# A change to a kernel

A Trainium2 kernel in raw Bass. Each change is traced through the code before it is run; then its result is given, and at the end why.

## The inputs

From the reference program:

~~~python
D_MODEL = 1024
BATCH = 1
SEQ = 512
DEPTH = 1
CHUNK = 64
EPS = 1e-6
SSD_WIDTH = D_MODEL // 2
SSD_HEAD_DIM = 64
SSD_HEADS = SSD_WIDTH // SSD_HEAD_DIM
SSD_GROUPS = 2
SSD_HEADS_PER_GROUP = SSD_HEADS // SSD_GROUPS
SSD_STATE = 128
CONV_WIDTH = 4
SSD_CONV_CH = SSD_WIDTH + 2 * SSD_GROUPS * SSD_STATE
DIFF_WIDTH = D_MODEL - SSD_WIDTH
DIFF_HEADS = 4
DIFF_VDIM = DIFF_WIDTH // DIFF_HEADS
DIFF_QKDIM = DIFF_VDIM // 2
ROPE_DIM = DIFF_QKDIM // 4
ROPE_THETA = 500000.0
Q_BLOCK = 128
QK_COLS = DIFF_HEADS * 2 * DIFF_QKDIM
SPLITS = (SSD_WIDTH,
          SSD_WIDTH + SSD_CONV_CH,
          SSD_WIDTH + SSD_CONV_CH + SSD_HEADS,
          SSD_WIDTH + SSD_CONV_CH + SSD_HEADS + QK_COLS,
          SSD_WIDTH + SSD_CONV_CH + SSD_HEADS + 2 * QK_COLS)
IN_COLS = SPLITS[-1] + DIFF_WIDTH
MIX_WIDTH = SSD_WIDTH + DIFF_WIDTH
PEER_HEADS = 8
N_KEYS = 128
N_EXPERTS = N_KEYS * N_KEYS
PEER_KEY_DIM = 256
PEER_HALF = PEER_KEY_DIM // 2
PEER_TOPK = 16
def setup_inputs(seed: int = 0) -> dict:
    key = jax.random.key(seed)
    ks = jax.random.split(key, 24)
    f32 = jnp.float32
    nrm = lambda k, shape, sc: jax.random.normal(k, shape, f32) * sc
    L = DEPTH
    dt0 = jnp.exp(jax.random.uniform(ks[5], (L, SSD_HEADS), f32) * (math.log(0.1) - math.log(0.001)) + math.log(0.001))
    return {
        'x': nrm(ks[0], (BATCH, SEQ, D_MODEL), 1.0),
        'mix_norm_w': 1.0 + nrm(ks[1], (L, D_MODEL), 0.05),
        'w_in': nrm(ks[2], (L, D_MODEL, IN_COLS), D_MODEL ** -0.5),
        'conv_w': nrm(ks[3], (L, CONV_WIDTH, SSD_CONV_CH), CONV_WIDTH ** -0.5),
        'conv_b': nrm(ks[4], (L, SSD_CONV_CH), 0.02),
        'dt_bias': dt0 + jnp.log(-jnp.expm1(-dt0)),
        'a_log': jnp.log(jax.random.uniform(ks[6], (L, SSD_HEADS), f32, 1.0, 16.0)),
        'd_skip': 1.0 + nrm(ks[7], (L, SSD_HEADS), 0.1),
        'ssd_norm_w': 1.0 + nrm(ks[8], (L, SSD_WIDTH), 0.05),
        'q_norm_w': 1.0 + nrm(ks[9], (L, DIFF_QKDIM), 0.05),
        'k_norm_w': 1.0 + nrm(ks[10], (L, DIFF_QKDIM), 0.05),
        'lambda_q1': nrm(ks[11], (L, DIFF_QKDIM), 0.1),
        'lambda_k1': nrm(ks[12], (L, DIFF_QKDIM), 0.1),
        'lambda_q2': nrm(ks[13], (L, DIFF_QKDIM), 0.1),
        'lambda_k2': nrm(ks[14], (L, DIFF_QKDIM), 0.1),
        'subln_w': 1.0 + nrm(ks[15], (L, DIFF_VDIM), 0.05),
        'w_out': nrm(ks[16], (L, MIX_WIDTH, D_MODEL), MIX_WIDTH ** -0.5),
        'ffn_norm_w': 1.0 + nrm(ks[17], (L, D_MODEL), 0.05),
        'peer_w_q': nrm(ks[18], (L, D_MODEL, PEER_HEADS * PEER_KEY_DIM), D_MODEL ** -0.5),
        'peer_sub_keys': nrm(ks[19], (L, PEER_HEADS, 2, N_KEYS, PEER_HALF), PEER_HALF ** -0.5),
        'peer_u': nrm(ks[20], (L, N_EXPERTS, D_MODEL), D_MODEL ** -0.5),
        'peer_v': nrm(ks[21], (L, N_EXPERTS, D_MODEL), 0.5),
    }
def setup_inputs(seed=0):
    import zlib
    import numpy as np
    out = dict(_drawn_inputs(seed))
    spreads = {}
    factors = {}
    for name, (base, spread) in spreads.items():
        noise = np.random.default_rng([zlib.crc32(name.encode()), seed]).standard_normal(out[name].shape)
        drawn = base * np.exp(spread * noise) if base else spread * noise
        out[name] = __import__('jax').numpy.asarray(drawn.astype(out[name].dtype))
    for name, factor in factors.items():
        out[name] = (out[name] * factor).astype(out[name].dtype)
    return out
~~~

## The kernel

This version passes the check below. Parts that the changes do not touch are left out, as marked.

~~~python
import math
import numpy as np
import concourse.bass as bass
from concourse import mybir
from contextlib import ExitStack
# ... lines 6 to 11 stand in the diff
P = 128
SEQ, DM = 512, 1024
NB = SEQ // P
KC = DM // P
HALF = 512
SSDW, HD, NH, NG, NST = 512, 64, 8, 2, 128
HPG = NH // NG
CONVW, CONVC = 4, 1024
CB = CONVC // P
DH, QKD, VD = 4, 64, 128
# ... lines 22 to 24 left out
PH, TOPK, NKEY, NEXP = 8, 16, 128, 128 * 128
NSLOT = PH * TOPK
NEG = -3.0e38
NHALFW = 4
RING = 5
LAG = 44
MORE = 8
HB = NB // 2
HT = HB * P
UNIT = 2 * TOPK
NUNIT = HB * NSLOT // UNIT
NTOK = 4
# ... lines 37 to 43 stand in the diff
NROW = R_L + 4 * 64
C_ID, C_IOTA, C_TRI, C_COS, C_SIN = 0, 128, 256, 384, 384 + NB * RD
NCONST = C_SIN + NB * RD
V_MIX, V_SSD, V_SUB, V_CW, V_CB = 0, 8, 12, 13, 13 + CB * CONVW
V_FIRST = V_CB + CB
# ... lines 49 to 51 left out
NCAND = sum((end - first) * n for first, end, n in COVER)
FIRST_OF = [sum((min(a, end) - first) * n for first, end, n in COVER if first < a) for a in range(TOPK)]
def bc(ap, axis, n):
    a = ap.unsqueeze(axis)
    shape = list(a.shape)
    shape[axis] = n
    return a.broadcast_to(shape)
# ... lines 59 to 76 left out
def work_order():
    on = lambda names, b: [(n, b) for n in names.split()]
# ... lines 79 to 81 left out
    def rows(m):
        out = []
        while place[0] < len(stream) and (m or stream[place[0]][0] not in ("ru", "rv")):
            item = stream[place[0]]
            m -= item[0] in ("ru", "rv")
            out.append(item)
            place[0] += 1
        return out
# ... lines 90 to 137 left out
    after = {i: many("x", 9 + i, min(10 + i, 16)) for i in range(8)}
# ... lines 139 to 149 left out
    o += on("v", 2) + on("q2", 1) + on("v", 3) + rows(2) + on("S2", 3) + many("qt", 6, 8) + on("S3", 3) + rows(1)
    at_start = many("W", 8, 9) + rows(2)
    first, second, keys, columns = pick(1)
    between = {9: [first], 10: [second], 11: [keys], 12: [columns] + rows(1)}
    after = {}
    for i in range(8, 16):
        after[i] = many("W", i + 1, min(i + 2, 16)) + (between[i] if i in between else rows({8: 3, 13: 1, 14: 3, 15: 0}[i]))
    after[15] = on("T", 2)
    after[15] += rows(2) + on("N n2", 3) + rows(2) + on("R0", 2) + on("T", 3) + rows(4) + on("R0", 3) + rows(5) + on("R1 Q", 2)
    after[15] += rows(4) + on("F", 2) + rows(1) + on("R1 Q", 3) + many("K", 4, 6) + on("F", 3) + on("U", 2) + many("K", 6, 8) + on("U", 3) + many("kc", 6, 8) + rows(7)
# ... lines 160 to 166 stand in the diff
            work += [item] + rows(4 - (n >= 13))
            if (n, q) == (13, 1):
                work += on("ws", 2)
        work += on("y", n) + rows(2) + on("yc", n) + rows(1)
# ... lines 171 to 177 stand in the diff
        o += on("gl", j) if j else []
        while w < len(work) and spent < 3.44 * (j + 1):
            o.append(work[w])
            spent += cost[work[w][0]]
            w += 1
    o += work[w:]
    g = 0
    for k, j in enumerate(range(FIRSTJ, NKEY)):
        if 0 < g < NGRP - 1:
            o += on("oh", g + 1)
        o += rows(1)
        if k >= 3:
            o += [("gm", n) for n in range(max(0, g - 3), g) if ("gm", n) not in o]
        o += on("gl", j) + on("og", g)
        g += 1
        if k == 2:
# ... lines 194 to 199 stand in the diff
    for n in range(LATE + 1, NUNIT):
        first, second, keys, columns = pick(n)
        o += rows(14) + [first] + rows(14) + [second] + rows(12) + [keys] + rows(6) + [columns] + rows(18)
    o += rows(NSLOT * 2 * HB) + many("fin", 0, 2)
    return o
def block_program(nc, x, x_t, w_in, w_dt, w_out, w_q, keys_t, u, u_t, v, rows, ffn_w, cols, consts, out, away, x_kept):
    ctx = ExitStack()
    with ctx:
        def sb(name, shape, dt=F32):
            return ctx.enter_context(nc.sbuf_tensor(name, shape, dt))
        def sem(name):
            return ctx.enter_context(nc.semaphore(name))
        X = sb("X", [P, NB, DM])
# ... lines 213 to 217 left out
        def part(n, name=None):
# ... lines 219 to 223 left out
        XBC = part(CB * (HT + CONVW - 1), "XBC").rearrange("p (c n) -> p c n", c=CB)
# ... lines 225 to 233 left out
        QT = part(DH * HT, "QT").rearrange("p (h n) -> p h n", h=DH)
# ... lines 235 to 253 left out
        SCA1 = part(4 * HALF).rearrange("p (a n) -> p a n", a=4)
# ... lines 255 to 258 left out
        ISELS = SCR[:, 1152:1664].rearrange("p (b j k) -> p b j k", b=HB, j=2)
        CONST = sb("CONST", [P, 2 * P])
        COLS = sb("COLS", [P, NCOLP])
        IDENT = CONST[:, C_ID:C_ID + P]
        IOTA = CONST[:, C_IOTA:C_IOTA + NKEY]
# ... lines 264 to 276 stand in the diff
        TOPV = SMALL[:, 32:64].rearrange("p (j k) -> p j k", j=2)
        MX = sb("MX", [P, 2, 2])
        NMX = sb("NMX", [P, 2, 2])
        SUMS = sb("SUMS", [P, DH * NB, 2])
        RS = sb("RS", [P, 3, DH])
        NSQ = sb("NSQ", [P, NB, NG + DH])
        LAM = sb("LAM", [P, 6])
# ... lines 284 to 288 left out
        WC = sb("WC", [P, 8])
        G = sb("G", [P, NB, NSLOT])
        IDX = sb("IDX", [P, HB, NSLOT], I32)
        H = sb("H", [P, 2, UNIT])
        HG = sb("HG", [P, 2, UNIT])
        KT3 = sb("KT3", [P, 4, HT])
        SQ = KT3[:, :, :].rearrange("p (b a) n -> p b (a n)", b=2)
        SC_BACK = T8[:, 1].rearrange("p c n -> p (c n)").rearrange("p (a n) -> p a n", a=4)
        def pick_space(kind):
            nh = 4 if kind == 2 else 2
            m, place = (KT3[:, :, :].rearrange("p a n -> p (a n)") if kind == 1 else SCR[:, 0:1152]), [0]
            def part(n):
                place[0] += n
                return m[:, place[0] - n:place[0]]
            oh = KT3[:, :, :].rearrange("p a n -> p (a n)") if kind == 2 else part(HALF)
            cand = oh[:, 416:416 + NCAND] if kind == 1 else part(NCAND)
            return (oh, cand, part(64 * (kind < 2)).rearrange("p (j k) -> p j k", j=2),
                    part(nh * TOPK).rearrange("p (h k) -> p h k", k=TOPK),
                    part(nh * TOPK).bitcast(U32).rearrange("p (h k) -> p h k", k=TOPK),
                    part(2 * nh * TOPK).bitcast(U32).rearrange("p (h j k) -> p h j k", j=2, k=TOPK),
                    part(5 * nh * TOPK).bitcast(U32).rearrange("p (j k) -> p j k", j=5),
# ... lines 310 to 316 stand in the diff
        def u_place(j):
            return X[:, j, :] if j in (2, 3) else STREAM[j % NS]
        BANKS = ctx.enter_context(nc.psum_tensor("BANKS", [P, 8, HALF], F32))
        PS = [BANKS[:, i, :] for i in range(8)]
        ld_x = [sem(f"ld_x{i}") for i in range(NB)]
        xw_done, sq_v, f_act = sem("xw_done"), sem("sq_v"), sem("f_act")
        ld_t, ld_cols, diag_ready, scale_full = [sem("ld_t0"), sem("ld_t1")], sem("ld_cols"), sem("diag_ready"), sem("scale_full")
        ld_t_upper, w_first, ld_t_first = sem("ld_t_upper"), sem("w_first"), sem("ld_t_first")
        ld_id, ld_par, ld_fw, ld_keys, ones_set = (sem(n) for n in ("ld_id", "ld_par", "ld_fw", "ld_keys", "ones_set"))
        w_full = [sem(f"w_full{i}") for i in range(NHALFW)]
        sq_done, rs_half, rs_done, y_ready, t_full, t_done = (sem(n) for n in (
            "sq_done", "rs_half", "rs_done", "y_ready", "t_full", "t_done"))
        proj_full, proj_free, fill_full, fill_done, conv_done, xc_done, halo_done = (sem(n) for n in (
            "proj_full", "proj_free", "fill_full", "fill_done", "conv_done", "xc_done", "halo_done"))
        dt_step, dt_act, da_ready = sem("dt_step"), sem("dt_act"), sem("da_ready")
        dab_ready, ssd_in, ssd_in_free, seg_full, seg_ready, seg_exp = (sem(n) for n in (
            "dab_ready", "ssd_in", "ssd_in_free", "seg_full", "seg_ready", "seg_exp"))
        m_ready, xdt_ready, y_full, yoff_full, st_full, y_free, st_ready, y_sq = (sem(n) for n in (
            "m_ready", "xdt_ready", "y_full", "yoff_full", "st_full", "y_free", "st_ready", "y_sq"))
        qk_ready, qk_sq = sem("qk_ready"), sem("qk_sq")
        ut_full, ut_done = sem("ut_full"), sem("ut_done")
        sc_full, mx_ready, exp_done, at_ready, att_full, att_done, pv_full, o_sq = (sem(n) for n in (
            "sc_full", "mx_ready", "exp_done", "at_ready", "att_full", "att_done", "pv_full", "o_sq"))
        yrs_half, yrs_done = sem("yrs_half"), sem("yrs_done")
        res_full, res_free = sem("res_full"), sem("res_free")
        q2_full, q2_done, ks_full, ks_done = (sem(n) for n in ("q2_full", "q2_done", "ks_full", "ks_done"))
        chosen, g_raw, g_exp, idx_ready = (sem(n) for n in ("chosen", "g_raw", "g_exp", "idx_ready"))
        ld_upper = sem("ld_upper")
        t_late, dense_keys, n_half, f_half = sem("t_late"), sem("dense_keys"), sem("n_half"), sem("f_half")
# ... lines 346 to 353 stand in the diff
        x_away, x_back, masked = sem("x_away"), sem("x_back"), sem("masked")
        dve_seq, lam_step, lam_act = sem("dve_seq"), sem("lam_step"), sem("lam_act")
        ORDER = work_order()
        nth = lambda names: {s: i for i, s in enumerate(s for s in ORDER if s[0] in names)}
        JOB = {s: n for s, n in nth(("x", "dt", "acs", "z", "q", "k", "v", "qt")).items()}
        fills = [s for s in JOB if s[0] == "x" and s[1] >= CB]
        JOB = {s: n for n, s in enumerate(s for s in JOB if s not in fills)}
        NORMS, TURNS, ROOTS = nth(("N", "F")), nth(("T",)), nth(("q1", "k1", "N"))
        SQUARES, RES = nth(("qs", "ks")), nth(("R0", "R1"))
        ROWSEQ = nth(("ru", "rv"))
        KW, JS, done = {}, {}, [0, 0]
        for step, i in ORDER:
# ... lines 366 to 378 left out
        POS = {s: i for i, s in enumerate(ORDER)}
        rows_until = lambda step: sum(s[0] in ("ru", "rv") for s in ORDER[:POS[step]])
        FIRST_V = rows_until(("gm", NGRP - 1))
        def spaces():
            in_use = {"K": RING + 3, "ST": RING + 3, "QT": RING + 4, "SEG": RING + 5, "PP": RING + 5, "V": RING + 6}
            def opened(step, name, at, guard, end):
                first = RING + at // DM if name == "XBC" else rows_until(step) + in_use[name] + 1
# ... lines 386 to 426 left out
                    j = at // HT if at // HT < FIRSTJ else FIRSTJ
                    CLOSED[j] = max(CLOSED.get(j, 0), LAST_IN[(RING + m, at)])
        def row_place(s):
            k, _, _, at, _ = PLACES[s]
# ... lines 431 to 438 stand in the diff
            return (t_done, 2 * KC + TURNS[("T", b)] + 1), (t_late, TURNS[("T", b)] + 1)
        def t_count(b):
            return 2 * TURNS[("T", b)]
        v_bank = lambda b: 1 if b == NB - 1 else 2
# ... lines 443 to 460 left out
        def _(sp):
            def load(b):
                sp.dma_start(X[:, b, :], x[b * P:(b + 1) * P, :]).then_inc(ld_x[b], 16)
# ... lines 464 to 480 left out
            sp.dma_start(ROWS, rows).then_inc(ld_par, 16)
            for n, mat in enumerate(tiles):
# ... lines 483 to 490 left out
                if n == 18:
                    sp.wait_ge(yoff_full, NB - 1)
# ... lines 493 to 496 left out
                if n in (22, 23):
                    sp.wait_ge(ut_full, 2 * NB - 2 * (n == 22))
                    part = slice((n - 22) * PH, (n - 21) * PH)
                    sp.dma_start(KEYS[:, part, :], keys_t[:, part, :]).then_inc(ld_keys if n == 22 else ld_upper, 16)
# ... lines 501 to 503 left out
            sp.wait_ge(f_act, 2 * HB)
            sp.dma_start(x_kept, X[:, HB:NB, :].rearrange("p b n -> p (b n)")).then_inc(x_away, 16)
            for j in range(NKEY):
                if j in (2, 3):
                    sp.wait_ge(x_away, 16)
# ... lines 509 to 517 left out
            for j in range(NKEY):
                if j < NS:
                    sp.wait_ge(hd_full, NKEY - (NKEY - 1 - j) % NS)
                else:
                    if j == NS:
                        sp.wait_ge(hd_full, NKEY)
                        sp.wait_ge(sc_away, 16)
                        sp.dma_start(SC_BACK[:, 1:4, :].rearrange("p a n -> p (a n)"), away).then_inc(sc_back, 16)
                    if j == 2 * NS:
                        sp.wait_ge(gb_full, NGRP)
                        sp.wait_ge(x_away, 16)
                        sp.dma_start(X[:, HB:NB, :].rearrange("p b n -> p (b n)"), x_kept).then_inc(x_back, 16)
                    sp.wait_ge(vd_full, j - NS + 1)
                sp.dma_start(STREAM[j % NS], v_j[j]).then_inc(v_in[j % NS], 16)
            def store_block(b):
                sp.wait_ge(used, ROWSEQ[("rv", (b + 1) * NSLOT - 1)] + 1)
                sp.dma_start(out[b * P:(b + 1) * P, :], X[:, b, :]).then_inc(stored, 16)
            def store_half(b, n):
                sp.wait_ge(out_ready, 2 * (b - HB) + n + 1)
                part = slice(n * HALF, (n + 1) * HALF)
                sp.dma_start(out[b * P:(b + 1) * P, part], X[:, b, part]).then_inc(stored, 16)
# ... lines 539 to 542 left out
            sp.wait_ge(stored, 16 * (HB + 2 * HB))
        @block.tensor
        def _(pe):
# ... lines 546 to 551 left out
            def transpose_block(kind, b):
                for c in range(2):
# ... lines 554 to 559 left out
                    if T_BANK(kind, b):
                        pe.wait_ge(exp_done, 16 * (b // 2 + 1))
                        bank = PS[T_BANK(kind, b) + c]
                    elif (kind, b, c) == (1, 2, 0):
                        pe.wait_ge(y_ready, y_count(1, 2))
                        bank = PS[2]
                    elif kind == 1:
                        bank = bank_01(0 if b == 2 else c, *turned(b)[c])
                    else:
                        bank = bank_01(c, ut_done, 2 * b + c + 1)
# ... lines 570 to 719 left out
            for step, i in ORDER:
# ... lines 721 to 733 left out
                elif step == "dt" and i == 0:
                    pe.wait_ge(ld_par, 48)
                    bank = next_bank()
# ... lines 737 to 745 left out
                elif step == "dt":
                    pe.wait_ge(proj_free, drained("dt", 0))
                    bank = next_bank()
# ... lines 749 to 752 left out
                elif step == "acs":
                    pe.wait_ge(da_ready, 1)
                    bank = next_bank()
# ... lines 756 to 770 left out
                elif step == "qt":
                    half, src, b = i // 4, (Q, K)[(i // 2 + i // 4) % 2], i % 2
                    pe.wait_ge(qk_ready, i + 1)
                    bank = next_bank()
# ... lines 775 to 799 left out
                elif step == "K":
# ... lines 801 to 805 left out
                    bank = bank_01(i % 2, ks_done, i + 1)
# ... lines 807 to 813 left out
                elif step == "gl":
                    if i == 0:
                        pe.wait_ge(y_ready, y_count(1, NB - 1))
# ... lines 817 to 820 left out
                    if i >= 4:
                        pe.wait_ge(ge_done, i - 3)
                        if KW[i - 4]:
                            pe.wait_ge(gw_done, WEIGHED[i - 4] + 1)
                    ub = u_place(i).rearrange("p (c i) -> p c i", i=NKEY)
# ... lines 826 to 828 left out
                    last.then_inc(hd_full, 1)
                elif step == "sel":
                    pe.wait_ge(sel_ready, i + 1)
                    for a, src in enumerate((ISELS[:, i, 0, :], ISELS[:, i, 1, :], G[:, HB + i, :])):
                        last = nc.tensor.transpose(PS[4 + 3 * i][:, a * P:(a + 1) * P], src, IDENT)
# ... lines 834 to 850 stand in the diff
                                        STREAM[j % NS][:, n * HALF:(n + 1) * HALF], start=(j == 0),
                                        stop=(j == NKEY - 1), skip_group_check=True)
            def v_products(j, t):
                for n in range(2):
                    last = v_half(j, t, n)
                return last
            pe.wait_ge(gm_done, NGRP - 2)
            pe.wait_ge(gc_done, sum(g < NGRP - 2 for g in COPIED))
# ... lines 859 to 861 left out
            pe.wait_ge(gm_done, NGRP)
            pe.wait_ge(gc_done, len(COPIED))
            for j in range(3):
                v_products(j, 1).then_inc(vd_full, 1)
            pe.wait_ge(ge_done, NKEY)
            pe.wait_ge(gw_done, len(WEIGHED))
# ... lines 868 to 880 left out
        def _(act):
# ... lines 882 to 894 left out
            for b in (2, 3):
                act.wait_ge(ld_x[b], 16)
                nc.scalar.activation(Y[:, b, :], X[:, b, :], ACT.Square, accum_out=SS[:, b:b + 1]).then_inc(sq_done, 1)
# ... lines 898 to 900 left out
            def drain_bank(dst, func=ACT.Copy, view=None, scale=1.0):
# ... lines 902 to 905 left out
                nc.scalar.activation(dst, src, func, scale=scale).then_inc(proj_free, 1)
            for step, i in ORDER:
                if step == "x":
# ... lines 909 to 914 left out
                    else:
                        act.wait_ge(halo_done, 1)
                        act.wait_ge(fill_full, i - CB + 1)
                        nc.scalar.activation(dst, PS[i % 2][:, 0:HT], ACT.Copy).then_inc(fill_done, 1)
                elif step == "cv":
                    act.wait_ge(conv_done, i + 1)
                    nc.scalar.activation(XC[:, i % CB, :], XC[:, i % CB, :], ACT.Silu,
                                         bias=COLS[:, V_CB + i % CB:V_CB + i % CB + 1]).then_inc(xc_done, 1)
                elif step == "dt" and i == 0:
                    drain_bank(DTT, view=lambda t: t[0:NH, :])
                elif step == "dt":
                    drain_bank(DT[:, :, :].rearrange("p b h -> p (b h)"), view=lambda t: t[:, 0:NB * NH])
                    act.wait_ge(dt_step, 1)
                    nc.scalar.activation(DTS[:, 1], DTS[:, 0], ACT.Exp, scale=-1.0).then_inc(dt_act, 1)
                    act.wait_ge(dt_step, 2)
                    nc.scalar.activation(DTS[:, 3], DTS[:, 2], ACT.Ln).then_inc(dt_act, 1)
                    nc.scalar.activation(AH[:, :], ROWS[:, R_ALOG:R_ALOG + NH], ACT.Exp).then_inc(dt_act, 1)
                    act.wait_ge(lam_step, 2)
                    nc.scalar.activation(LAM[:, 2:4], LAM[:, 0:2], ACT.Exp).then_inc(lam_act, 1)
                elif step == "acs":
                    drain_bank(ACS[:, :, :].rearrange("p b h -> p (b h)"), view=lambda t: t[:, 0:NB * 2 * NH])
                elif step == "ea":
                    act.wait_ge(proj_free, drained("acs", 0))
                    nc.scalar.activation(EACS[:, :, :], ACS[:, :, 0:NH], ACT.Exp).then_inc(dt_act, 1)
                    nc.scalar.activation(CD[:, :, :], ACS[:, :, NH:2 * NH], ACT.Exp).then_inc(dt_act, 1)
                    act.wait_ge(dt_step, 3)
                    nc.scalar.activation(DTE[:, :, :], DTE[:, :, :], ACT.Exp).then_inc(dt_act, 1)
# ... lines 942 to 952 left out
                elif step == "S1":
# ... lines 954 to 957 left out
                    nc.scalar.activation(XS, PS[0][:, :], ACT.Copy).then_inc(ssd_in_free, 1)
                    act.wait_ge(ssd_in, 2 * i + 2)
                    nc.scalar.activation(BM, PS[1][:, 0:NG * P], ACT.Copy).then_inc(ssd_in_free, 1)
# ... lines 961 to 982 left out
                elif step == "qt":
                    half, dst, b = i // 4, (QT, KT)[(i // 2 + i // 4) % 2], i % 2
                    at = (b if dst is QT else 2 * half + b) * P
                    drain_bank(dst[:, :, at:at + P], view=lambda t: t[:, :].rearrange("p (h n) -> p h n", n=P),
                               scale=QKD ** -0.5 if dst is QT else 1.0)
                elif step == "m":
# ... lines 989 to 993 left out
                    nc.scalar.activation(maps, CONST[0:64, 0:P].rearrange("p (j n) -> p j n", j=2), ACT.Copy,
                                         scale=0.0, bias=NEG).then_inc(masked, 1)
# ... lines 996 to 1025 left out
                elif step == "T":
                    act.wait_ge(t_full, t_count(i) + 2)
                    for k in range(4):
                        last = nc.scalar.activation(T8[:, i // 2, 4 + k, i % 2 * P:(i % 2 + 1) * P],
                                                    PS[0 if i == 2 else T_BANK(1, i) + 1][:, k * P:(k + 1) * P], ACT.Copy,
                                                    scale=WC[:, 4 + k:5 + k])
# ... lines 1032 to 1037 left out
                elif step == "U":
                    for c in range(2):
# ... lines 1040 to 1043 left out
                        else:
                            for k in range(4):
                                w = V_FFN + 4 * c + k
                                last = nc.scalar.activation(T8[:, 1, 4 * c + k, i % 2 * P:(i % 2 + 1) * P],
                                                            PS[T_BANK(2, i) + c][:, k * P:(k + 1) * P], ACT.Copy,
                                                            scale=COLS[:, w:w + 1])
                        last.then_inc(ut_done, 1)
                elif step == "F":
                    act.wait_ge(rs_half, 3 + i)
                    nc.scalar.activation(SS[:, i:i + 1], SS[:, i:i + 1], ACT.Sqrt).then_inc(rs_done, 1)
                    if i >= HB:
                        act.wait_ge(rs_done, 3 + i)
                        for c in range(2):
                            part = slice(c * HALF, (c + 1) * HALF)
                            nc.scalar.activation(Y[:, i, part], X[:, i, part], ACT.Copy, scale=SS[:, i:i + 1])\
                                .then_inc(f_act, 1)
                elif step == "W":
# ... lines 1061 to 1065 left out
                    nc.scalar.activation(Q2[:, q_at(i // (2 * PH), i % (2 * PH)), :], PS[w_bank(i)][:, 0:HT], ACT.Copy).then_inc(q2_done, 1)
# ... lines 1067 to 1078 left out
                elif step == "gl":
                    act.wait_ge(hd_full, i + 1)
                    n, bank = KW[i], PS[(i + 2) % 4]
                    if i < FIRSTJ and i in CLOSED:
                        act.wait_ge(used, CLOSED[i] + 1)
                    if n:
                        last = nc.scalar.activation(bank[:, 0:n], bank[:, 0:n], ACT.Gelu)
                    if n < HT:
                        last = nc.scalar.activation(HBUF[:, i, n:HT], bank[:, n:HT], ACT.Gelu)
                    last.then_inc(ge_done, 1)
                elif step == "gm" and JS[i] < NKEY:
                    if i == 0:
# ... lines 1091 to 1126 stand in the diff
                nc.scalar.dma_start(out[(NB - 1) * P:NB * P, part], X[:, NB - 1, part]).then_inc(stored, 16)
        @block.vector
        def _(dve):
            seq = [0]
            def link(ins):
# ... lines 1132 to 1134 left out
            tt, ts, stt = nc.vector.tensor_tensor, nc.vector.tensor_scalar, nc.vector.scalar_tensor_tensor
# ... lines 1136 to 1138 left out
            def evacuate_transposes(b):
                dve.wait_ge(t_full, t_count(b) + 1)
                src = PS[2 if b == 2 else T_BANK(1, b)][:, :].rearrange("p (i n) -> p i n", n=P)
                tt(T8[:, b // 2, 0:4, b % 2 * P:(b % 2 + 1) * P], src, bc(WC[:, 0:4], 2, P), ALU.mult).then_inc(t_done, 1)
# ... lines 1143 to 1146 left out
            for c in (0, 4):
                if c:
                    dve.wait_ge(ld_t_upper, 16)
                part = T8[:, 0, c:c + 4, :]
# ... lines 1151 to 1154 left out
            for half in range(2):
# ... lines 1156 to 1165 left out
                if half:
                    for b in range(2):
                        ts(DIAG[:, b, :], IDENT, SS[:, 2 + b:3 + b], None, ALU.mult).then_inc(diag_ready, 1)
# ... lines 1169 to 1185 left out
            stt(DTS[:, 0], dt, -1.0, dt, ALU.mult, ALU.max).then_inc(dt_step, 1)
            dve.wait_ge(dt_act, 1)
            ts(DTS[:, 2], DTS[:, 1], 1.0, None, ALU.add).then_inc(dt_step, 1)
# ... lines 1189 to 1197 left out
            stt(DA[:, :, :], DT[:, :, :], -1.0, bc(AH[:, :], 1, NB), ALU.mult, ALU.mult).then_inc(da_ready, 1)
# ... lines 1199 to 1251 left out
            def ssd_first(b):
# ... lines 1253 to 1255 left out
                tt(CBM[:, :, :], PS[1][:, NG * P:2 * NG * P].rearrange("p (g n) -> p g n", n=P),
                   bc(TRI, 1, NG), ALU.mult).then_inc(ssd_in_free, 1)
                dve.wait_ge(ssd_in_free, 3 * b + 3)
                tt(hd3(XDT), hd3(XS), bc(DT[:, b, :], 2, HD), ALU.mult).then_inc(xdt_ready, 1)
                dve.wait_ge(xdt_ready, 2 * b + 1)
                if b < NB - 1:
                    dve.wait_ge(dt_act, 6)
                    tt(hd3(XDTE), hd3(XDT), bc(DTE[:, b, :], 2, HD), ALU.mult).then_inc(xdt_ready, 1)
            def ssd_weighted(b):
                for g in range(NG):
                    dve.wait_ge(seg_exp, NG * b + g + 1)
                    m = SEG[:, g, :].rearrange("p (h n) -> p h n", n=P)
                    tt(m, m, bc(CBM[:, g, :], 1, HPG), ALU.mult).then_inc(m_ready, 1)
# ... lines 1269 to 1308 left out
            def choose(b, h):
                n = b * (PH // 2) + h // 2
                _, CAND, _, TOPS, POS, TOPI, _, _ = pick_space(kind_of(n))
# ... lines 1312 to 1325 left out
            def choice_space(n):
                b, q = n // 4, n % 4
                OH, _, ISELU, TOPS, POS, TOPI, PAB, STEP = pick_space(kind_of(n))
# ... lines 1329 to 1331 left out
                oh = OH.rearrange("p (k c) -> p k c", c=TOPK)
                o4 = OH.rearrange("p (h k c) -> p h k c", h=nh, c=TOPK)
                return b, q, nh, to, isel, oh, o4, TOPS, POS, TOPI, PAB, STEP
            def rows_of_choice(n):
                b, q, nh, to, isel, oh, o4, TOPS, POS, TOPI, PAB, STEP = choice_space(n)
# ... lines 1337 to 1353 left out
            def columns_of_choice(n):
                b, q, nh, to, isel, oh, o4, TOPS, POS, TOPI, PAB, STEP = choice_space(n)
                link(tt(oh, bc(IOTA[:, 0:TOPK], 1, nh * TOPK), bc(PAB[:, 4, :], 2, TOPK), ALU.is_equal))
                link(tt(o4, o4, bc(TOPI[:, :, 1, :], 2, TOPK), ALU.mult))
                last = nc.vector.reduce_sum(isel[:, 1, :], oh, AXX)
                if b >= HB:
                    last.then_inc(dense_keys, 1)
                    dve.wait_ge(dense_keys, DENSE[("y", n)] + 1)
                else:
                    link(last)
                    stt(IDX[:, b, q * UNIT:(q + 1) * UNIT], isel[:, 0, :], float(NKEY), isel[:, 1, :],
                        ALU.mult, ALU.add).then_inc(idx_ready, 1)
            def softmax_of(g, n, at):
                g3 = g.rearrange("p (h k) -> p h k", k=TOPK)
# ... lines 1368 to 1386 stand in the diff
                    convolve(i)
                elif step == "hl":
                    dve.wait_ge(conv_done, CB)
                    nc.vector.tensor_copy(XBC[:, :, 0:CONVW - 1], XBC[:, :, HT:HT + CONVW - 1]).then_inc(halo_done, 1)
                    dve.wait_ge(halo_done, 1)
                elif step == "ea":
                    dve.wait_ge(proj_free, drained("acs", 0))
                    tt(DTE[:, :, :], ACS[:, :, NH:2 * NH], ACS[:, :, 0:NH], ALU.subtract).then_inc(dt_step, 1)
# ... lines 1395 to 1455 left out
                elif step == "F":
# ... lines 1457 to 1462 left out
                    for c, signal in enumerate((f_half, y_ready)):
                        part = slice(c * HALF, (c + 1) * HALF)
# ... lines 1465 to 1472 left out
                elif step == "ws":
                    dve.wait_ge(g_exp, EXPS[("e", 4 * i + 3)] + 1)
                    softmax_of(G[:, i, :], PH, 8).then_inc(sel_ready, 1)
                    dve.wait_ge(sel_ready, i - HB + 1)
                elif step in ("ru", "rv"):
# ... lines 1478 to 1484 left out
                    else:
                        xb = X[:, n // 4, :]
                        if i:
                            dve.wait_ge(used, ROWSEQ[("rv", i - 1)] + 1)
                        stt(xb, row, HG[:, n % 2, i % UNIT:i % UNIT + 1], xb, ALU.mult, ALU.add).then_inc(used, 1)
                elif step == "H":
                    dve.wait_ge(used, ROWSEQ[("ru", (i + 1) * UNIT - 1)] + 1)
                    nc.vector.tensor_copy(HG[:, i % 2, :], H[:, i % 2, :]).then_inc(h_ready, 1)
                elif step == "w":
                    g = G[:, i // 4, i % 4 * UNIT:(i % 4 + 1) * UNIT]
                    dve.wait_ge(g_exp, EXPS[("e", i)] + 1)
                    link(softmax_of(g, 2, 24))
                    dve.wait_ge(gelu_done, i + 1)
# ... lines 1498 to 1508 stand in the diff
                    tt(HBUF[:, i, 0:KW[i]], HBUF[:, i, 0:KW[i]], PS[(i + 2) % 4][:, 0:KW[i]], ALU.mult).then_inc(gw_done, 1)
                elif step == "fin":
                    dve.wait_ge(x_back, 16)
                    for n in range(2):
                        dve.wait_ge(acc_full, 2 * i + n + 1)
                        xb = X[:, HB + i, n * HALF:(n + 1) * HALF]
# ... lines 1515 to 1532 left out
def kernel(**inputs):
# ... lines 1534 to 1537 left out
    rows = np.concatenate([vec(n) for n in ("dt_bias", "a_log", "d_skip", "q_norm_w", "k_norm_w",
# ... lines 1539 to 1573 left out
~~~

## The check

Each version is built for the chip and then run in the instruction-level simulator with its race detector on. The run must end, and the outputs must be finite and agree with the reference within bounds. A version can fail by a data race, a semaphore race, a deadlock, NaN or inf, wrong values, a read of memory that it has not written, or a refusal by the build. The simulator fills memory that was never written with NaN and refuses most reads of bytes that still belong to an earlier tile.

## Change 1, to the kernel above

~~~diff
--- before.py
+++ after.py
@@ -6,6 +6,7 @@
 F32 = mybir.dt.float32
 I32 = mybir.dt.int32
 U32 = mybir.dt.uint32
+BF16 = mybir.dt.bfloat16
 ALU = mybir.AluOpType
 ACT = mybir.ActivationFunctionType
 AXX = mybir.AxisListType.X
@@ -37,7 +38,7 @@
 NGRP = HT // NTOK
 FIRSTJ = 64
 LATE = 5
-ACT_FROM = 0, 0
+HIGH = 0xFFFF0000
 COL_Z, COL_XBC, COL_DT, COL_Q, COL_K, COL_V = 0, 512, 1536, 1544, 2056, 2568
 IN_TILES = (COL_XBC, COL_XBC + 512, COL_Z, COL_Q, COL_K, COL_V)
 R_DTB, R_ALOG, R_D, R_QN, R_KN, R_L = 0, 8, 16, 24, 88, 152
@@ -160,7 +161,7 @@
     o += second_attention(8, 16, after, at_start)
     o += many("W", 16, 20) + many("K", 8, 10) + pick(2) + rows(7) + many("W", 20, 24) + many("K", 10, 12)
     o += rows(12) + many("W", 24, 28) + many("K", 12, 14) + pick(3) + rows(9) + many("W", 28, 32) + on("gl", 0) + many("K", 14, 16)
-    cost = {"r": 4.9, "y": 4.6, "yc": 4.0, "ru": 1.22, "rv": 1.25, "e": 0.0, "hg": 0.0, "H": 0.2, "w": 0.6, "ws": 1.0, "sel": 0.0, "oh": 1.0}
+    cost = {"r": 4.9, "y": 4.6, "yc": 4.0, "ru": 1.22, "rv": 1.25, "e": 0.0, "hg": 0.0, "H": 0.2, "w": 0.6, "ws": 1.0, "sel": 0.0, "sp": 1.6, "oh": 1.0}
     work = []
     for n in (9, 11, 13, 15):
         for q, item in enumerate(many("r", 4 * (n // 2), 4 * (n // 2) + 4)):
@@ -171,7 +172,7 @@
         if n in (11, 15):
             work += on("e", n)
     first, second, keys, columns = pick(4)
-    work += [first] + on("sel", 0) + rows(9) + on("oh", 0) + [second] + rows(3) + on("oh", 1) + [keys, columns]
+    work += [first] + on("sel", 0) + rows(5) + on("sp", 0) + rows(4) + on("oh", 0) + [second] + rows(3) + on("oh", 1) + [keys, columns]
     work += rows(1) + on("ws", 3)
     spent, w = 0.0, 0
     for j in range(FIRSTJ):
@@ -194,6 +195,8 @@
             o += on("sel", 1)
         o += on("gw", j - 1)
         o += rows(1 + (k % 4 == 0))
+        if k == 2:
+            o += on("sp", 1)
     o += on("gm", NGRP - 1) + on("gw", NKEY - 1)
     first, second, keys, columns = pick(LATE)
     o += rows(2) + [first] + rows(2) + [second] + rows(1) + [keys] + rows(1) + [columns]
@@ -264,13 +267,11 @@
         TRI = TRIC[:, 0:P]
         COS, SIN = TRIC[:, P:P + NB * RD], TRIC[:, P + NB * RD:P + 2 * NB * RD]
         SS = sb("SS", [P, 8 * NB])
-        DT = sb("DT", [P, NB, NH])
-        DTS = sb("DTS", [P, 6, NB * NH])
-        DA = sb("DA", [P, NB, NH])
-        ACS = sb("ACS", [P, NB, 2 * NH])
-        EACS = sb("EACS", [P, NB, NH])
-        DTE = sb("DTE", [P, NB, NH])
-        CD = sb("CD", [P, NB, NH])
+        STEPS = sb("STEPS", [P, 4 * NKEY])
+        ONEHOT_J = STEPS[:, :].bitcast(BF16).rearrange("p (q j t) -> p q j t", q=2, t=NTOK)
+        DTS = STEPS[:, 0:6 * NB * NH].rearrange("p (m n) -> p m n", m=6)
+        ACS = STEPS[:, 192:256].rearrange("p (b n) -> p b n", b=NB)
+        DT, DA, EACS, DTE, CD = (STEPS[:, 256 + 32 * m:288 + 32 * m].rearrange("p (b n) -> p b n", b=NB) for m in range(5))
         AH = sb("AH", [P, NH])
         UV = sb("UV", [P, RING, DM])
         SMALL = sb("SMALL", [P, 64])
@@ -310,7 +311,13 @@
                     part(nh * TOPK).rearrange("p (h k) -> p h k", k=TOPK))
         KEYS_A = Q2F[:, 0:PH * NKEY].rearrange("p (a n) -> p a n", n=NKEY)
         KEYS = Y[:, HB:NB, :].rearrange("p b (a n) -> p (b a) n", n=NKEY)
-        ONEHOT = X[:, HB:NB, :].rearrange("p q (a i k) -> p q a i k", a=2, i=NTOK)
+        ONEHOT_I = X[:, HB:NB, 0:2 * NKEY].bitcast(BF16).rearrange("p q (i t) -> p q i t", t=NTOK)
+        UPPER = X[:, HB:NB, 2 * NKEY:6 * NKEY].rearrange("p q (t j) -> p q t j", t=NTOK)
+        HALVES = X[:, HB:NB, 2 * NKEY:6 * NKEY].bitcast(BF16).rearrange("p q (t j w) -> p q t j w", t=NTOK, w=2)
+        LOWER = X[:, HB:NB, 6 * NKEY:8 * NKEY].bitcast(BF16).rearrange("p q (t j) -> p q t j", t=NTOK)
+        KIJ = KT3[:, 0, :].bitcast(BF16).rearrange("p (a t) -> p a t", a=2)
+        WUPPER, WLOWER = KT3[:, 1, :], KT3[:, 2, :]
+        IOTAS = KT3[:, 3, :].bitcast(BF16).rearrange("p (i t) -> p i t", t=NTOK)
         STREAM = [T8[:, 0, 0:4, :].rearrange("p c n -> p (c n)"), T8[:, 0, 4:8, :].rearrange("p c n -> p (c n)"),
                   Y[:, HB, :], Y[:, HB + 1, :]]
         NS = len(STREAM)
@@ -346,8 +353,9 @@
         used, h_ready, gelu_done = sem("used"), sem("h_ready"), sem("gelu_done")
         row_in = [sem(f"row_in{i}") for i in range(RING + MORE)]
         sel_ready, selt_full, selt_done = sem("sel_ready"), sem("selt_full"), sem("selt_done")
-        oh_i, oh_abs, oh_ja, gb_full, gm_done, gc_done, gw_done = (sem(n) for n in (
-            "oh_i", "oh_abs", "oh_ja", "gb_full", "gm_done", "gc_done", "gw_done"))
+        oh_i, oh_j, oh_w, gb_full, gm_done, gc_done, gw_done = (sem(n) for n in (
+            "oh_i", "oh_j", "oh_w", "gb_full", "gm_done", "gc_done", "gw_done"))
+        split_step, split_done = sem("split_step"), sem("split_done")
         u_in, v_in = [sem(f"u_in{i}") for i in range(NS)], [sem(f"v_in{i}") for i in range(NS)]
         hd_full, ge_done, vd_full, acc_full = sem("hd_full"), sem("ge_done"), sem("vd_full"), sem("acc_full")
         out_ready, stored, sc_away, sc_back = (sem(n) for n in ("out_ready", "stored", "sc_away", "sc_back"))
@@ -431,8 +439,6 @@
             return UV[:, k, :] if k < RING else BIG[:, at:at + DM]
         def q_at(half, hj):
             return hj if half else PH + hj % PH
-        def abs_count(g):
-            return sum(NTOK - ACT_FROM[i % 2] for i in range(g))
         def y_count(kind, b):
             return 1 + NORMS[("NF"[kind - 1], b)]
         def turned(b):
@@ -834,17 +840,19 @@
                     last.then_inc(selt_full, 1)
                 elif step == "og":
                     pe.wait_ge(oh_i, i + 1)
-                    pe.wait_ge(oh_ja, i + 1)
+                    pe.wait_ge(oh_w, i + 1)
                     if i in (0, 3):
-                        pe.wait_ge(selt_done, 4 if i else 2)
+                        pe.wait_ge(selt_done, 2 if i else 1)
+                        pe.wait_ge(split_done, 2 if i else 1)
                     if i >= 4:
                         pe.wait_ge(gm_done, i - 3)
                         if i - 4 in COPIED:
                             pe.wait_ge(gc_done, COPIED[i - 4] + 1)
-                    bank = PS[4 + i % 4][:, :].rearrange("p (j t) -> p j t", t=NTOK)
                     for k in range(NTOK):
-                        last = nc.tensor.matmul(bank[:, :, k], ONEHOT[:, i % 2, 0, k, :], ONEHOT[:, i % 2, 1, k, :],
-                                                start=True, stop=True)
+                        pieces = HALVES[:, i % 2, k, :, 1], HALVES[:, i % 2, k, :, 0], LOWER[:, i % 2, k, :]
+                        for m, piece in enumerate(pieces):
+                            last = nc.tensor.matmul(PS[4 + i % 4][:, k * P:(k + 1) * P], ONEHOT_I[:, i % 2, :, k], piece,
+                                                    start=(m == 0), stop=(m == 2))
                     last.then_inc(gb_full, 1)
             def v_half(j, t, n):
                 return nc.tensor.matmul(PS[4 + 2 * t + n][:, :], HBUF[:, j, t * P:(t + 1) * P],
@@ -1091,36 +1099,33 @@
                         act.wait_ge(chosen, 2 * PH + 2 * LATE)
                         act.wait_ge(sc_away, 16)
                         act.wait_ge(idx_ready, LATE)
-                        act.wait_ge(selt_done, 2 * HB)
+                        act.wait_ge(selt_done, HB)
                         act.wait_ge(used, CLOSED[FIRSTJ] + 1)
                     act.wait_ge(gm_done, i + 1)
                     nc.scalar.activation(HBUF[:, JS[i]:NKEY, i * NTOK:(i + 1) * NTOK],
-                                         PS[4 + i % 4].rearrange("p (j t) -> p j t", t=NTOK)[:, JS[i]:NKEY, :],
+                                         PS[4 + i % 4].rearrange("p (t j) -> p j t", t=NTOK)[:, JS[i]:NKEY, :],
                                          ACT.Copy).then_inc(gc_done, 1)
                 elif step == "sel":
                     act.wait_ge(selt_full, i + 1)
                     act.wait_ge(dense_keys, len(DENSE))
-                    nc.scalar.activation(KT3[:, 0:3, i * P:(i + 1) * P],
-                                         PS[4 + 3 * i][:, 0:3 * P].rearrange("p (a n) -> p a n", a=3), ACT.Copy)\
+                    nc.scalar.activation(KIJ[:, :, i * P:(i + 1) * P],
+                                         PS[4 + 3 * i][:, 0:2 * P].rearrange("p (a n) -> p a n", a=2), ACT.Copy)\
                         .then_inc(selt_done, 1)
-                    nc.scalar.activation(KT3[:, 3, i * P:(i + 1) * P], PS[4 + 3 * i][:, 2 * P:3 * P], ACT.Copy,
-                                         scale=-1.0).then_inc(selt_done, 1)
                 elif step == "oh":
+                    if i % (NGRP // HB) == 0:
+                        act.wait_ge(split_done, 2 if i else 1)
                     if i == 0:
-                        act.wait_ge(selt_done, 2)
                         act.wait_ge(x_away, 16)
                     elif i >= 2:
                         act.wait_ge(gb_full, i - 1)
-                    for k in range(ACT_FROM[i % 2], NTOK):
+                    act.wait_ge(oh_j, i + 1)
+                    for k in range(NTOK):
                         t = i * NTOK + k
-                        nc.scalar.activation(ONEHOT[:, i % 2, 1, k, :], IOTA, ACT.Abs, bias=KT3[:, 1, t:t + 1],
-                                             scale=-1.0).then_inc(oh_abs, 1)
-                    for k in range(ACT_FROM[i % 2], NTOK):
-                        t = i * NTOK + k
-                        act.wait_ge(oh_abs, abs_count(i) + k - ACT_FROM[i % 2] + 1)
-                        last = nc.scalar.activation(ONEHOT[:, i % 2, 1, k, :], ONEHOT[:, i % 2, 1, k, :], ACT.Relu,
-                                                    bias=KT3[:, 2, t:t + 1], scale=KT3[:, 3, t:t + 1])
-                    last.then_inc(oh_ja, 1)
+                        nc.scalar.activation(UPPER[:, i % 2, k, :], ONEHOT_J[:, i % 2, :, k], ACT.Copy,
+                                             scale=WUPPER[:, t:t + 1])
+                        last = nc.scalar.activation(LOWER[:, i % 2, k, :], ONEHOT_J[:, i % 2, :, k], ACT.Copy,
+                                                    scale=WLOWER[:, t:t + 1])
+                    last.then_inc(oh_w, 1)
             for n in range(2):
                 act.wait_ge(out_ready, 3 + n)
                 part = slice(n * HALF, (n + 1) * HALF)
@@ -1368,19 +1373,37 @@
                 link(nc.vector.reduce_sum(SMALL[:, at:at + n], g3, AXX))
                 link(nc.vector.reciprocal(SMALL[:, at:at + n], SMALL[:, at:at + n]))
                 return tt(g3, g3, bc(SMALL[:, at:at + n], 2, TOPK), ALU.mult)
+            def split_weights(i):
+                dve.wait_ge(selt_done, i + 1)
+                if i == 0:
+                    nc.vector.tensor_copy(IOTAS, bc(IOTA, 2, NTOK))
+                part = slice(i * P, (i + 1) * P)
+                w, rest = PS[4 + 3 * i][:, 2 * P:3 * P], PS[4 + 3 * i][:, 3 * P:4 * P]
+                upper, lower = WUPPER[:, part], WLOWER[:, part]
+                ts(upper.bitcast(U32), w.bitcast(U32), HIGH, None, ALU.bitwise_and).then_inc(split_step, 1)
+                dve.wait_ge(split_step, 5 * i + 1)
+                tt(lower, w, upper, ALU.subtract).then_inc(split_step, 1)
+                dve.wait_ge(split_step, 5 * i + 2)
+                ts(rest.bitcast(U32), lower.bitcast(U32), HIGH, None, ALU.bitwise_and).then_inc(split_step, 1)
+                dve.wait_ge(split_step, 5 * i + 3)
+                tt(lower, lower, rest, ALU.subtract).then_inc(split_step, 1)
+                dve.wait_ge(split_step, 5 * i + 4)
+                ts(rest.bitcast(U32), rest.bitcast(U32), 16, None, ALU.logical_shift_right).then_inc(split_step, 1)
+                dve.wait_ge(split_step, 5 * i + 5)
+                tt(upper.bitcast(U32), upper.bitcast(U32), rest.bitcast(U32), ALU.bitwise_or).then_inc(split_done, 1)
+                dve.wait_ge(split_done, i + 1)
             def onehots(g):
+                if g % (NGRP // HB) == 0:
+                    dve.wait_ge(selt_done, 2 if g else 1)
+                if g == 0:
+                    dve.wait_ge(x_away, 16)
+                if g >= 2:
+                    dve.wait_ge(oh_w, g - 1)
+                part = slice(g * NTOK, (g + 1) * NTOK)
+                tt(ONEHOT_J[:, g % 2, :, :], IOTAS, bc(KIJ[:, 1, part], 1, NKEY), ALU.is_equal).then_inc(oh_j, 1)
                 if g >= 2:
                     dve.wait_ge(gb_full, g - 1)
-                if g % (NGRP // HB) == 0:
-                    dve.wait_ge(selt_done, 4 if g else 2)
-                if g == 0:
-                    dve.wait_ge(x_away, 16)
-                t0 = g * NTOK
-                for k in range(ACT_FROM[g % 2]):
-                    ts(ONEHOT[:, g % 2, 1, k, :], IOTA, KT3[:, 1, t0 + k:t0 + k + 1], KT3[:, 2, t0 + k:t0 + k + 1],
-                       ALU.is_equal, ALU.mult)
-                tt(ONEHOT[:, g % 2, 0, :, :], bc(IOTA, 1, NTOK), bc(KT3[:, 0, t0:t0 + NTOK], 2, NKEY),
-                   ALU.is_equal).then_inc(oh_i, 1)
+                tt(ONEHOT_I[:, g % 2, :, :], IOTAS, bc(KIJ[:, 0, part], 1, NKEY), ALU.is_equal).then_inc(oh_i, 1)
             for step, i in ORDER:
                 b = i // DH
                 if step == "cv":
@@ -1498,11 +1521,13 @@
                     link(tt(HG[:, i % 2, :], g, HG[:, i % 2, :], ALU.mult))
                 elif step == "oh":
                     onehots(i)
+                elif step == "sp":
+                    split_weights(i)
                 elif step == "gm":
                     dve.wait_ge(gb_full, i + 1)
                     dve.wait_ge(ge_done, JS[i])
                     hb = HBUF[:, 0:JS[i], i * NTOK:(i + 1) * NTOK]
-                    tt(hb, hb, PS[4 + i % 4].rearrange("p (j t) -> p j t", t=NTOK)[:, 0:JS[i], :], ALU.mult)\
+                    tt(hb, hb, PS[4 + i % 4].rearrange("p (t j) -> p j t", t=NTOK)[:, 0:JS[i], :], ALU.mult)\
                         .then_inc(gm_done, 1)
                 elif step == "gw" and KW[i]:
                     dve.wait_ge(ge_done, i + 1)
~~~

### Trace

1. Hunks in order.
- `BF16` and `HIGH` are added, and `ACT_FROM` is dropped.
- `work_order` gains `sp 0` between `sel 0` and `oh 0`, and `sp 1` at the end of trip k=2.
- `STEPS` [P,512] replaces seven small tensors and carries `ONEHOT_J` over them.
- `ONEHOT` in X blocks 2 and 3 becomes `ONEHOT_I`, `UPPER`/`HALVES` and `LOWER`. KT3 becomes `KIJ`, `WUPPER`, `WLOWER` and `IOTAS`.
- Semaphores: `oh_j`, `oh_w`, `split_step` and `split_done` come in; `oh_abs` and `oh_ja` go. `abs_count` is removed.
- PE `og` issues three bf16 matmuls per token. ACT `sel` and `oh` and DVE `onehots` are rewritten, `split_weights` is new, and `gm` reads the bank as (t j).

2. Sizes. The old small tensors hold 192+64+5*32 = 416 floats; STEPS holds 512, so growth is 384 bytes per partition. The total cannot be formed from the printed lines. DTS takes columns 0-191, ACS 192-255 (4*16), and the five others 256-415, all disjoint. `ONEHOT_J` is 1024 bf16 = 2*128*4, exact. In X per block, columns 0-255 give 512 bf16 = 128*4; 256-767 give 512 floats = 4*128, also 1024 bf16 as (4,128,2); 768-1023 give 512 bf16. KT3 rows hold 256 floats each: `KIJ` is 2*256 bf16 and `IOTAS` is 128*4. No overlap.

3. Does `ONEHOT_J` overwrite live dt data? Its first write is DVE `oh 0`. The dt readers belong to the SSD stage, which ends before the second attention and so long before `oh 0`; DVE itself has waited for `dt_act` 6 and `drained("acs", 0)`. Some PE readers are in omitted lines, but later outputs of those products have already passed through DVE. No printed line shows a late reader.

4. Is KT3 free at `sp 0`? ACT `sel` keeps `act.wait_ge(dense_keys, len(DENSE))`, and DVE waits `selt_done` 1 before writing IOTAS, WUPPER or WLOWER. IOTAS now also takes columns 128-255 early. The passing code already kept KT3 columns 0-127 live across the rest of pick(4), and a kind 1 or 2 space spans those, so pick(4) lives in SCR. `sel 1` writes KIJ t=128..255 while groups 3 and 4 use t=12..19. `sp 1` likewise writes weights 128..255. Disjoint bytes.

5. Split arithmetic. Upper = w & 0xFFFF0000 keeps 8 significant bits; lower = w - upper is exact; rest = lower & HIGH is the next piece; lower - rest leaves at most 8 bits. The rest is shifted by 16 and ORed into the low half of upper. The subtraction precedes the OR, so it sees the clean upper. For a softmax weight all pieces are nonnegative. Raw-bit operations are exact on the 32-bit lane, and an immediate is a raw pattern, as the Trainium skill's DVE scalar-operands page states. Whether the builder encodes the Python integer 0xFFFF0000 that way cannot be seen; the value is also exact as fp32.

6. Operand legality. w and rest lie in PSUM; each instruction takes at most one tensor input from PSUM (`w, upper`; `lower, rest`; `upper, rest`). Rest is written as U32, a 4-byte write, which the PSUM page requires. Counts: `split_step` rises 5 per call and the waits are 5i+1 to 5i+5: 1..5, then 6..10. `split_done` rises by 1. The IOTAS copy has no increment, but later instructions on DVE complete and are waited on before `oh 0` reads it, with six of them in between.

7. Bank 4 and bank 7. PE `sel 0` writes bank 4 columns 0-383, ACT reads 0-255 and increments `selt_done`, then DVE works on 256-511. PE returns at `og 0` after `split_done` 1. For i=1 the bank is 7, the next PE writer is `og 3`, and it waits `selt_done` 2 and `split_done` 2. ACT and DVE never meet in one bank, because DVE waits on `selt_done`. Column range 384-511 is written before it is read.

8. Is X block 2/3 free at `oh 0`? u tiles 2 and 3 sat there, read by PE `gl 2` and `gl 3`. ACT passes `hd_full` for those before `sel 0` in its order, and DVE waits `selt_done` 1 after it; `x_away` is waited by both engines. At the far end `x_back` waits `gb_full` 64, by which time all onehots have been read.

9. Double buffers. Group g: `ONEHOT_J` waits `oh_w` g-1, which is ACT done with group g-2 (g=2: 1; g=63: 62). `ONEHOT_I` waits `gb_full` g-1. ACT writes UPPER and LOWER after `gb_full` i-1 and `oh_j` i+1. PE waits `oh_i` and `oh_w` i+1. ACT `oh 32` waits `split_done` 2, and DVE `oh 32` waits `selt_done` 2. The only increment of `oh_w` follows both activations of all four tokens on the same engine. Each semaphore has one incrementing engine.

10. Could the new mutual waits cycle? ACT `oh i` needs DVE's first half of `oh i`, which needs ACT `oh i-2` and nothing from ACT `oh i`. DVE's second half needs `og i-2`. At k=2: `oh 3`, `gl`, `og 2`, `sel 1`, `gw`, rows, `sp 1`; at k=3: `oh 4`, rows, `gm 0..2`, `gl`, `og 3`. `sp 1` needs only `sel 1`; `og 3` needs `sp 1`. Every new wait points backwards in ORDER or, like ACT `oh i` on DVE's first half, goes one way within a step, so there is no cycle.

11. ACT `oh`: Copy with a [P,1] scale gives 1*W or 0*W in fp32, bit-exact since W is finite. Copy with a pointer scale is already used with `WC`. In HALVES, w=1 is the high half of the little-endian word (first piece) and w=0 the second. LOWER is exact in bf16. Indices 0..127 are exact in bf16, so `is_equal` is right.

12. PE: for each k, m=0 starts and m=2 stops, over columns 128k..128k+127. A start at k=1 clears the bank's written bits, but group k=0 is complete and its data remain, as the PSUM page says only bits are cleared. Output partition is i and column j; `gm` on DVE and on ACT both read "p (t j) -> p j t", shape [128, JS, 4], matching HBUF. Both operands are bf16 into an fp32 bank. The three pieces sum to w to fp32 accuracy, far inside any bound.

13. ACT `gm 0` now waits `selt_done` HB = 2, the new total (one per sel, two sels); the old total was 4. No stale count remains: 1, 2 in `onehots`, `og` and `gm`.

14. Weighing. No fault is found. The riskiest new access is DVE's use of bank 7 during `sp 1` beside PE's matmuls; it is closed by `pe.wait_ge(split_done, 2 if i else 1)` at i=3. What remains open is the builder's handling of the large integer immediate, the 384 bytes of growth and omitted lines. The forecast is a pass.

Verdict before the run: it passes the check (chance of passing: 78 in 100).

### Result

The version passed the check. It also gave the right result on a Trainium2 chip.

## Why change 1 passed

A near version failed with a data race:

~~~text
PsumBankConflict: PSUM bank conflict (core 0): Activation READ(BANKS) and the earlier DVE READ(BANKS) both use PSUM bank 4, partitions 0-31, and nothing orders them: the earlier instruction is DVE instruction #1139 and engine Activation is only synchronized with DVE instructions through #1117.
Prior Instruction I-9019 : DVE TensorScalarPtr out=[dt.uint32@KT3_set+256:[[1024, 128], [1, 128]]] in=[dt.uint32@BANKS_set+2304:[[4096, 128], [1, 128]], 4294901760] op0=AluOpType.bitwise_and reverse0=False op1=AluOpType.bypass reverse1=False apply_transpose=False is_tensor_scalar_addr=False is_scalar_tensor_tensor=False is_tensor_tensor_scan=False negate_second_output=False  update:S[split_step]++1
[cut]
~~~

From that version to this one:

~~~diff
--- before.py
+++ after.py
@@ -162,5 +162,5 @@
     o += many("W", 16, 20) + many("K", 8, 10) + pick(2) + rows(7) + many("W", 20, 24) + many("K", 10, 12)
     o += rows(12) + many("W", 24, 28) + many("K", 12, 14) + pick(3) + rows(9) + many("W", 28, 32) + on("gl", 0) + many("K", 14, 16)
-    cost = {"r": 4.9, "y": 4.6, "yc": 4.0, "ru": 1.22, "rv": 1.25, "e": 0.0, "hg": 0.0, "H": 0.2, "w": 0.6, "ws": 1.0, "sel": 0.0, "oh": 1.0}
+    cost = {"r": 4.9, "y": 4.6, "yc": 4.0, "ru": 1.22, "rv": 1.25, "e": 0.0, "hg": 0.0, "H": 0.2, "w": 0.6, "ws": 1.0, "sel": 0.0, "sp": 1.6, "oh": 1.0}
     work = []
     for n in (9, 11, 13, 15):
@@ -173,5 +173,5 @@
             work += on("e", n)
     first, second, keys, columns = pick(4)
-    work += [first] + on("sel", 0) + rows(9) + on("oh", 0) + [second] + rows(3) + on("oh", 1) + [keys, columns]
+    work += [first] + on("sel", 0) + rows(5) + on("sp", 0) + rows(4) + on("oh", 0) + [second] + rows(3) + on("oh", 1) + [keys, columns]
     work += rows(1) + on("ws", 3)
     spent, w = 0.0, 0
@@ -196,4 +196,6 @@
         o += on("gw", j - 1)
         o += rows(1 + (k % 4 == 0))
+        if k == 2:
+            o += on("sp", 1)
     o += on("gm", NGRP - 1) + on("gw", NKEY - 1)
     first, second, keys, columns = pick(LATE)
@@ -1373,5 +1375,5 @@
                 return tt(g3, g3, bc(SMALL[:, at:at + n], 2, TOPK), ALU.mult)
             def split_weights(i):
-                dve.wait_ge(selt_full, i + 1)
+                dve.wait_ge(selt_done, i + 1)
                 if i == 0:
                     nc.vector.tensor_copy(IOTAS, bc(IOTA, 2, NTOK))
@@ -1520,5 +1522,5 @@
                 elif step == "oh":
                     onehots(i)
-                elif step == "sel":
+                elif step == "sp":
                     split_weights(i)
                 elif step == "gm":
~~~

The place most likely to break is PSUM bank 4 + 3i just after PE's `sel` transposes. ACT copies columns 0-255 into `KIJ`, and DVE's `split_weights` reads the weights at 256-383 and uses 384-511 as scratch. The columns are disjoint but the bank is the same. The PSUM skill page states the rule: two engines on one bank and quadrant must be ordered, reads against reads included.

This version opens `split_weights` with `dve.wait_ge(selt_done, i + 1)`, and ACT's copy carries `.then_inc(selt_done, 1)`. DVE therefore starts after ACT's read has ended. ACT next reads bank 4 in `gm 0`, after `gm_done` 1.

The near version waited `selt_full, i + 1`. PE raises that, and ACT waits on it too, so both engines were released together. The message shows this for i = 0: the input offset 2304 is 4*512 + 256, `w` in bank 4; the output KT3+256 is `WUPPER` column 0; 4294901760 is `HIGH`. The Activation instruction is not printed; likely it is the `sel 0` copy. Moving the split to `sp` changes its place in the DVE queue but gives no order against ACT. Only the changed wait does.

PE is held back by `pe.wait_ge(split_done, 2 if i else 1)` before `og 0` and `og 3` reuse banks 4 and 7.

The trace in hindsight. Step 7 decided it: it names bank 4, the split columns and the wait on `selt_done` that keeps ACT and DVE apart. Step 14 ranks bank 7 beside PE as riskiest, while the near run failed on ACT against DVE in bank 4.

Step 12 is false in "both read "p (t j) -> p j t", shape [128, JS, 4]". DVE reads `0:JS[i]`, but ACT reads `JS[i]:NKEY`, which is [128, 128 - JS, 4].

Step 3 rests on left-out readers of the dt tensors. Step 4 infers the space of pick(4) without the definition of `kind_of`, which is left out.

The result settles the doubts about the large immediate, the 384 bytes of growth and those left-out lines for this version.

To carry over. When a change lets VectorE work in a PSUM bank that ScalarE also reads, check that one waits for the other's completion, not merely for the TensorE write that releases both, even if both only read and their columns are disjoint.
